# A change to a kernel

A Trainium2 kernel in raw Bass. Each change is traced through the code before it is run; then its result is given, and at the end why.

## The inputs

From the reference program:

~~~python
D_MODEL = 1024
BATCH = 1
SEQ = 512
DEPTH = 1
GRID_W = 64
CTX_LEN = 256
N_HEADS = 8
N_KV_HEADS = 2
HEAD_DIM = 64
WINDOW = 128
BLOCK = 128
ROPE_BASE = 10000.0
M_HEADS = 4
M_DIM = 128
CHUNK = 128
CONV_W = 3
ATT_WIDTH = N_HEADS * HEAD_DIM
KV_WIDTH = N_KV_HEADS * HEAD_DIM
M_WIDTH = M_HEADS * M_DIM
MIX_WIDTH = ATT_WIDTH + M_WIDTH
IN_SPLITS = (ATT_WIDTH, KV_WIDTH, KV_WIDTH, M_WIDTH, M_WIDTH, M_WIDTH, M_WIDTH, 4 * M_HEADS)
IN_COLS = sum(IN_SPLITS)
N_EXPERTS = 16
EXPERT_FF = 512
CAPACITY = 2
EPS = 1e-6
NEG = -1e30
f32 = jnp.float32
DEPTH_2 = 2
A_HEADS = 8
IDX_HEADS = 4
IDX_DIM = 64
TOPK_MAX = 256
B_HEADS = 4
B_VDIM = 2 * HEAD_DIM
D_A = A_HEADS * HEAD_DIM
D_B = B_HEADS * B_VDIM
FFN_HIDDEN = -(-8 * D_MODEL // (3 * 256)) * 256
ROPE_THETA = 10000.0
DENSE_Q_BLOCK = 128
SPARSE_Q_BLOCK = 32
POS_OFFSET_MAX = 4096
D_IN = sum(IN_WIDTHS)
_drawn_inputs = setup_inputs
def setup_inputs(seed=0):
    out = dict(first_inputs(seed))
    for name, value in second_inputs(seed + 1).items():
        if name != "x":
            out[name + "_2"] = value
    return out
def setup_inputs(seed=0):
    import zlib
    import numpy as np
    out = dict(_drawn_inputs(seed))
    spreads = {}
    factors = {'norm1_w': 6.505,
     'norm2_w': 5.445,
     'q_norm_w': 8.0,
     'k_norm_w': 8.0,
     'sink': 8.0,
     'mlstm_norm_w': 5.97,
     'a_q_norm_2': 8.0,
     'a_k_norm_2': 8.0,
     'idx_k_norm_2': 5.566,
     'b_q_norm_2': 5.604,
     'b_k_norm_2': 6.222,
     'b_subln_2': 12.657,
     'ffn_norm_2': 2.829}
    for name, (base, spread) in spreads.items():
        noise = np.random.default_rng([zlib.crc32(name.encode()), seed]).standard_normal(out[name].shape)
        drawn = base * np.exp(spread * noise) if base else spread * noise
        out[name] = __import__('jax').numpy.asarray(drawn.astype(out[name].dtype))
    for name, factor in factors.items():
        out[name] = (out[name] * factor).astype(out[name].dtype)
    return out
~~~

## The kernel

This version passes the check below. Parts that the changes do not touch are left out, as marked.

~~~python
import numpy as np
import concourse.bass as bass
from concourse import mybir
from contextlib import ExitStack
F32 = mybir.dt.float32
F32R = mybir.dt.float32r
I32 = mybir.dt.int32
ALU = mybir.AluOpType
ACT = mybir.ActivationFunctionType
X = mybir.AxisListType.X
NEG = -1e30
EPS = 1e-6
# ... lines 13 to 47 left out
class Nothing:
    def op(self, *args, **kw):
# ... lines 50 to 56 stand in the diff
    def up(self, ins, *events):
        self.n += 1
        ins.then_inc(self.sem, 1)
        for e in events:
            if self.counted:
                assert self.at[e] >= self.n, e
            else:
                self.at[e] = self.n
        return (self.sem, self.n)
    def __getitem__(self, event):
        return (self.sem, self.at[event] if self.counted else self.at.get(event, 0))
# ... lines 68 to 75 left out
class Queue:
    def __init__(self, e):
        self.e, self.met = e, {}
    def wait_ge(self, sem, value):
        if self.met.get(sem.name, 0) < value:
            self.e.wait_ge(sem, value)
            self.met[sem.name] = value
class Banks:
    def __init__(self, T, first=0, n=8, shared=None):
        self.T, self.i, self.first, self.n = T, 0, first, n
        self.held, self.emptied = (shared.held, shared.emptied) if shared else (set(), [[] for _ in range(8)])
    def one(self):
        b = self.i % self.n
        while self.first + b in self.held:
            b = (b + 1) % self.n
        self.i = b + 1
        self.held.add(self.first + b)
        return self.first + b
# ... lines 94 to 100 left out
    def clear(self, *banks):
        for b in banks:
            for signal, event in self.emptied[b]:
                self.T.wait_ge(*signal[event])
    def give(self, b, *events):
        self.held.discard(b)
        self.emptied[b] = events
# ... lines 108 to 110 left out
def body(nc, d, out, ctx):
    def sb(name, shape, dt=F32):
        return ctx.enter_context(nc.sbuf_tensor(name, shape, dt))
    def sem(name):
        return ctx.enter_context(nc.semaphore(name))
    PS = ctx.enter_context(nc.psum_tensor("PS", [128, 4096], F32))
    def ps(b, n=512, m=128):
        return PS[0:m, 512 * b:512 * b + n]
    kept = CST["tokens"][0]
    cst = sb("cst", [128, kept])
    def C(name, a=0, b=None, p=128, p0=0):
        o, w = CST[name]
        return cst[p0:p, o + a:o + (w if b is None else b)]
    ident = C("ident")
    XT = sb("XT", [128, 8, 512])
# ... lines 126 to 131 left out
    sb("halves", [128, 8192])
    OPH = nc.alloc_sbuf_tensor_at("OPH", [128, 8, 512], F32R, offset=hx)
    OPL = nc.alloc_sbuf_tensor_at("OPL", [128, 8, 512], F32R, offset=hx + 16384)
# ... lines 135 to 141 stand in the diff
    RC2 = sb("RC2", [128, 4, 64])
    RS2 = sb("RS2", [128, 4, 64])
    CO = sb("CO", [128, 4, 40])
    AC8 = sb("AC8", [128, 2, 64])
    DN = sb("DN", [128, 2, 16])
    pos = sb("pos", [128, 4], I32)
    NRAW, NHL, NRX = 4, 3, 7
# ... lines 149 to 152 left out
    def mem(name, at, n, dt=F32):
        return nc.alloc_sbuf_tensor_at(name, [128, n], dt, offset=base + 4 * at)
# ... lines 155 to 157 left out
    FM, RX, RT = mem("FM", 0, 10752), mem("RX", 10752, 6144), mem("RT", 16896, 4096, F32R)
    RXS = [RX[:, 1024 * i:1024 * i + 1024] for i in range(6)] + [mem("RX6", 29184, 1024)[:, :]]
    RO, RH = mem("RO", 20992, 4096, F32R), mem("RH", 25088, 4096, F32R)
    MY = mem("MY", 20992, 8192, F32R)
    AL = mem("AL", 6144, 24756)
    MR, MQ = mem("MR", 6144, 8192, F32R), mem("MQ", 26016, 1024)
# ... lines 164 to 169 stand in the diff
        after, gain = None, None
    seq = []
    slot_of = [None] * (NRAW + NRX)
# ... lines 173 to 175 left out
    def plan(w, per, ncols, split, wide=False, pad=None, own=None, pool=False, at=None, place=None):
        first = len(seq)
        for k0 in range(0, w.shape[0] // 128, per):
# ... lines 179 to 213 left out
    def plan_row(w, ncols, pool=False):
        return plan(w, 2 if ncols > 256 else 4, ncols, True, pool=pool)
    def plan_col(w, pool=False):
        return [plan(w[:, n0:n0 + 256], 4, 256, True, pool=pool) for n0 in range(0, w.shape[1], 256)]
    J = {}
# ... lines 219 to 244 left out
    J["mod"] += [mod_rest[0:8], mod_rest[8:16]]
    J["out"] = [[plan(d["w_out"][0][512 * x:512 * x + 512, n0:n0 + 256], 4, 256, True, pool=(x == 0 and n0 < 768))[0]
# ... lines 247 to 277 stand in the diff
        J["upa", l] = plan_col(d["w_up_a_2"][l])
        J["out2", l] = plan_col(d["w_out_2"][l])
# ... lines 280 to 285 left out
    def signal(name):
        signals.append(Signal(sem(name)))
        return signals[-1]
# ... lines 289 to 294 stand in the diff
    scored, weighed = signal("scored"), signal("weighed")
    summed = signal("summed")
    copy_v, copy_a = signal("copy_v"), signal("copy_a")
    copied = Either(copy_v, copy_a)
    set_v, set_a = signal("set_v"), signal("set_a")
    sq, root, rstd = signal("sq"), signal("root"), signal("rstd")
    squares = signal("squares")
    scaled, nhi, nlo = signal("scaled"), signal("nhi"), signal("nlo")
# ... lines 303 to 308 left out
    added = signal("added")
    moe_v, moe_a = signal("moe_v"), signal("moe_a")
# ... lines 311 to 361 left out
    RSTR = SM[:, 356:360]
# ... lines 363 to 369 left out
    AC = SM[:, 300:324].rearrange("p (a k) -> p a k", a=3)
# ... lines 371 to 457 left out
    def programs(T, V, A, G, Y):
        B = Banks(T)
        D = Banks(T, 3, 4, B)
        PB = places
# ... lines 462 to 468 left out
        def act_hi(upto):
            while nxt["hi"] < min(upto, end["hi"]):
                q = seq[nxt["hi"]]
                nxt["hi"] += 1
                if not q.split:
                    continue
                A.wait_ge(wsem[q.slot], q.loaded)
                if q.half_before:
                    A.wait_ge(*prod["w", q.half_before.i])
                if q.pad:
                    A.wait_ge(*zero_p["hi", q.i])
                    h, s = widen(q, q.hi), widen(q, q.raw)
                    if q.gain:
                        A.wait_ge(*set_v["ac", "modB"])
                    for k in range(8):
                        hi.up(A.e.activation(h[:, k], s[:, k], ACT.Copy, scale=q.gain(k) if q.gain else 1.0), ("k", q.i, k),
                              *([("w", q.i)] if k == 7 else []))
                else:
                    hi.up(A.e.activation(q.fhi, q.flat, ACT.Copy), ("w", q.i))
        def dve_lo(upto):
            while nxt["lo_v"] < min(upto, end["lo_v"]):
                q = seq[nxt["lo_v"]]
                nxt["lo_v"] += 1
                if not q.split or q.pool:
                    continue
                if q.pad:
                    V.wait_ge(*zero_p["lo", q.i])
                    h, l, s = widen(q, q.hi), widen(q, q.lo), widen(q, q.raw)
                    for k in range(8):
                        V.wait_ge(*hi["k", q.i, k])
                        ends = [("w", q.i)] if k == 7 else []
                        if q.gain:
                            lo_v.up(V.e.scalar_tensor_tensor(l[:, k], s[:, k], q.gain(k), h[:, k].bitcast(F32),
                                                             ALU.mult, ALU.subtract), *ends)
                        else:
                            lo_v.up(V.e.tensor_tensor(l[:, k], s[:, k], h[:, k].bitcast(F32), ALU.subtract), *ends)
                else:
                    V.wait_ge(*hi["w", q.i])
                    lo_v.up(V.e.tensor_tensor(q.flo, q.flat, q.fhi.bitcast(F32), ALU.subtract), ("w", q.i))
# ... lines 508 to 517 left out
                    zero_p.up(G.e.tensor_copy(q.hi, zero), ("hi", q.i))
# ... lines 519 to 522 left out
        def take(i):
            q = seq[i]
            if q.split:
                T.wait_ge(*hi["w", i])
                T.wait_ge(*lo["w", i])
            else:
                T.wait_ge(wsem[q.slot], q.loaded)
            return q
# ... lines 531 to 534 left out
        def pe_rows(key, pieces, lhs, tiles, ncols, operand, emptied, after, between=lambda n: None):
# ... lines 536 to 556 left out
        def pe_cols(key, columns, rhs, N, operand, emptied, after):
            for c, pieces in enumerate(columns):
                bs = [B.one(), B.one()]
                K = sum(seq[i].kc for i in pieces)
# ... lines 561 to 581 left out
        def pe_sum(st, k, SQ, N):
            if k == 0:
                PB[st] = B.one()
                B.clear(PB[st])
            T.wait_ge(*sq[st, k])
            summed.up(T.e.matmul(ps(PB[st], N), C("ones"), SQ[:, k % SQ.shape[1], 0:N], start=(k == 0), stop=(k == 7)), (st, k))
            if k == 7:
                B.give(PB[st], (root, st))
# ... lines 590 to 597 left out
        def dve_rstd(st, N, R_):
            V.wait_ge(*root[st])
            rstd.up(V.e.reciprocal(R_[:, 0:N], R_[:, 0:N]), st)
        def dve_norm(nm, dst, src, N, by, shift, R_, TMP, between=lambda s: None):
# ... lines 602 to 618 left out
        def act_norm(nm, dst, N, shift, TMP, between=lambda k: None):
# ... lines 620 to 717 left out
                row_v.up(V.e.tensor_copy(o[:, :, 1, :], o[:, :, 0, :]), (r, "rows"))
# ... lines 719 to 721 left out
                row_v.up(V.e.tensor_copy(o[:, 320:384], o[:, 256:320]), (r, "rows"))
# ... lines 723 to 981 left out
        SHIFT = {"x1": lambda k: mod[:, 0, k, 0:1], "c1": lambda k: mod[:, 0, k, 1:2], "x2": lambda k: mod[:, 3, k, 0:1]}
        BY = {"x1": lambda k: AC[:, 0, k:k + 1], "c1": lambda k: AC[:, 1, k:k + 1], "x2": lambda k: AC[:, 2, k:k + 1]}
# ... lines 984 to 1232 left out
        def pe_block_turned(name, src, tidied, ring=B):
# ... lines 1234 to 1245 left out
        def dve_block_split(name, low, high, gain=None):
# ... lines 1247 to 1459 left out
        def rows(dr, ap, a=0, n=1):
# ... lines 1461 to 1516 left out
            step(V.e.tensor_tensor(aarg, mcol, mlast, ALU.subtract), "rows")
# ... lines 1518 to 1529 left out
        HN = in_(AR1, 16776, 1056).rearrange("p (d h e) -> p d h e", d=2, h=4)
# ... lines 1531 to 1606 left out
                    prod.up(T.e.matmul(ps(b2), C("ident", 32 * dr + h, 32 * dr + h + 1, 36).to_broadcast([36, 128]), MM,
                                       start=True, stop=True), ("mb", dr, h))
# ... lines 1609 to 1736 left out
        def dve_cells():
# ... lines 1738 to 1779 left out
            for n in range(11):
                if n < 8:
# ... lines 1782 to 1786 left out
                    hn, dn = HN[:, dr, :, 0:129], DN[:, dr, :]
# ... lines 1788 to 1837 left out
        def raw_halves(k):
            if k < 4:
                return OPH[:, k, :], OPL[:, k, :]
            return RT[:, 1024 * (k - 4):1024 * (k - 4) + 512], RT[:, 1024 * (k - 4) + 512:1024 * (k - 4) + 1024]
        def act_gained(nm, m):
            if nm == "x2":
                nhi.up(A.e.activation(raw_halves(m)[0], XT[:, m, :], ACT.Copy), (nm, m))
            else:
                nhi.up(A.e.activation(OPH[:, m, :], XT[:, m, :], ACT.Copy, scale=vc(nm[0], 8 * nm[1] + m)), (nm, m))
        def dve_gained(nm, m):
            V.wait_ge(*nhi[nm, m])
            if nm == "x2":
                high, low = raw_halves(m)
# ... lines 1851 to 1854 left out
        def act_square_added(key, m, SQ):
            if m >= 2:
                A.wait_ge(*squares[key, m - 1])
            sq.up(A.e.activation(SQ[:, min(m, 1), :], XT[:, m, :], ACT.Square), (key, m))
        def dve_square_added(key, m, SQ):
            if m > 1:
                V.wait_ge(*squares[key, m - 1])
            V.wait_ge(*sq[key, m])
            squares.up(V.e.tensor_tensor(SQ[:, 0, :], SQ[:, 0, :], SQ[:, 1, :], ALU.add), (key, m))
        def pe_sum_added(key, SQ):
            PB[key] = B.one()
            B.clear(PB[key])
            T.wait_ge(*squares[key, 6])
            T.e.matmul(ps(PB[key]), C("ones"), SQ[:, 0, :], start=True, stop=False)
# ... lines 1869 to 1880 left out
        def act_add_cols(key, columns, SQ, stat, nm=None):
            for c, pieces in enumerate(columns):
                for i in pieces:
                    act_hi(i + 3)
                if stat:
                    for m in (2 * c, 2 * c + 1):
                        A.wait_ge(*added[key, m])
# ... lines 1888 to 1892 left out
        def pe_add_cols(key, columns, rhs, operand, SQ, stat, also=lambda m: None):
            def after(m):
# ... lines 1895 to 1906 left out
            mm = mm3(ps(PB["router"]), (q.hi[:, k, :], q.lo[:, k, :]), raw_halves(k), k == 0, k == 7)
# ... lines 1908 to 1910 left out
        def pe_router_bias():
            q = seq[J["router"][0]]
            T.wait_ge(wsem[q.slot], q.loaded)
# ... lines 1914 to 1917 left out
                mm = T.e.matmul(ps(b, 16), SHIFT["x2"](k).to_broadcast([128, 128]), q.raw[:, k, :], start=(k == 0), stop=(k == 7))
# ... lines 1919 to 1937 left out
        def pool_out():
            G.wait_ge(*prod["cell", 7])
            pool_lo(J["router"][0] + 1)
        def summed_up(l):
            return {"x2": "out", 0: "moe", 1: ("ffo", 0, 1)}[l]
        def pe_root_rows(l):
            T.wait_ge(*root[summed_up(l)])
            b = B.one()
            B.clear(b)
            for t in range(4):
                mm = T.e.transpose(ps(b)[:, t:t + 1], RST[0:1, 128 * t:128 * t + 128], ident[0:1, 0:1])
# ... lines 1949 to 1955 stand in the diff
        sm = in_(FM, 8448, 16)
        GC, OF = in_(FM, 8464, 8), in_(FM, 8472, 8)
        AFX = mem("AFX", 8480, 192, F32R)[:, :].rearrange("p (t g a) -> p t g a", t=4, g=8)
        A16 = [in_(FM, 512 * i, 512)[0:16, :] for i in range(2)]
        T16 = in_(FM, 1024, 128)[0:16, :]
# ... lines 1961 to 2064 stand in the diff
        def pe_gate_up(g):
            PB["gu", g] = (B.one(), B.one())
            B.clear(*PB["gu", g])
# ... lines 2068 to 2078 stand in the diff
            B.give(PB["gu", g][1], (moe_v, ("act", g)))
        def pe_act_turned(g):
            T.wait_ge(*moe_v["act", g])
# ... lines 2082 to 2100 left out
        def pe_down(g):
            b = B.two()
# ... lines 2103 to 2117 stand in the diff
            g0, g1 = BACK[part]
            for g in range(g0, g1):
                T.wait_ge(*moe_v["oht", g])
            for m in ms:
                b = B.one()
                B.clear(b)
                for g in range(g0, g1):
                    T.wait_ge(*moe_v["y", g, m // 4])
# ... lines 2126 to 2131 left out
        def pe_moe():
# ... lines 2133 to 2142 left out
            T.wait_ge(*moe_v["aff"])
            b = B.one()
            B.clear(b)
            for t in range(4):
                mm = T.e.transpose(PS[0:16, 512 * b + 128 * t:512 * b + 128 * t + 128], AFF[:, t, :], ident)
# ... lines 2148 to 2155 stand in the diff
            for q in range(4):
                mm = T.e.transpose(ps(b)[:, 16 * q:16 * q + 16], A16[1][:, 128 * q:128 * q + 128], ident[0:16, 0:16])
# ... lines 2158 to 2160 left out
            T.wait_ge(*moe_v["mk"])
# ... lines 2162 to 2164 left out
            for r in range(3):
                mm = T.e.matmul(ps(b, 64)[:, 16 * r + 16:64].rearrange("p (t e) -> p t e", e=16), C("ones"),
                                MK[:, r, :].unsqueeze(1).to_broadcast([128, 3 - r, 16]), start=False, stop=(r == 2))
# ... lines 2168 to 2189 stand in the diff
                    pe_down(s - 1)
                if s < 8:
                    pe_act_turned(s)
            pe_back(4, range(0, 4))
        def pe_moe_last(n):
# ... lines 2195 to 2215 stand in the diff
                    A.wait_ge(*prod["gu", s, 0])
# ... lines 2217 to 2246 stand in the diff
            end["lo_v"] = J["idx", 0][0]
            V.wait_ge(*turned["rows", "x2"])
            V.wait_ge(*rstd.up(V.e.reciprocal(RSTR, ps(PB["rows", "x2"], 4)), ("rows", "x2")))
            V.wait_ge(*prod["router bias"])
# ... lines 2251 to 2255 left out
            step(V.e.tensor_tensor(LG, LG, sm[:, 0:4].unsqueeze(2).to_broadcast([128, 4, 16]), ALU.subtract), "far")
            V.wait_ge(*moe_a["exp"])
# ... lines 2258 to 2266 stand in the diff
                t8 = T16[:, 8 * (r % 2):8 * (r % 2) + 8]
                step(V.e.max(t8, A16[r % 2]))
# ... lines 2269 to 2272 left out
            V.wait_ge(*prod["slot"])
            step(V.e.scalar_tensor_tensor(SL, ps(PB["slot"], 64).rearrange("p (t e) -> p t e", t=4), 1.0, MK, ALU.add, ALU.mult),
                 "slot")
            step(V.e.tensor_scalar(SL, SL, -1.0, None, ALU.add))
            def onehot(x, q):
                moe_v.up(V.e.tensor_tensor(
# ... lines 2279 to 2301 stand in the diff
                    dve_back(back_at[s])
                if s:
                    for n in range(2):
                        high, low = ye(s - 1, n)
                        V.wait_ge(*moe_a["y", s - 1, n])
                        moe_v.up(V.e.scalar_tensor_tensor(low, ps(PB["y", s - 1] + n), GC[:, s - 1:s], high.bitcast(F32),
                                                          ALU.mult, ALU.subtract), ("y", s - 1, n))
# ... lines 2309 to 2320 stand in the diff
        HEADS_BEST = [("head", i, h) for i in (1, 2, 3) for h in range(4)]
        HEADS_BEST += [("best", i, x) for i in (1, 2, 3) for x in range(16)]
# ... lines 2323 to 2325 left out
        def index(l, who):
            for what, i, x in HEADS_BEST:
                n = 128 * (i + 1)
                score = SCO[i - 1]
                if what == "head" and who == "pe":
# ... lines 2331 to 2333 left out
                    for t in range(i + 1):
                        T.wait_ge(*copied[("idx", l), t, "q"])
                        T.wait_ge(*copied[("idx", l), t, "k"])
# ... lines 2337 to 2359 left out
                elif what == "best" and who == "dve":
# ... lines 2361 to 2365 left out
                    V.wait_ge(*idx_v.up(V.e.match_replace(z, t8, a, -3.0e38)))
# ... lines 2367 to 2371 left out
            for _ in range(n):
                next(steps_, None)
# ... lines 2374 to 2380 stand in the diff
            elif n == 1:
                pe_root_rows(1)
# ... lines 2383 to 2407 left out
        def pe_row_tile(q, m, t, b, key, i):
# ... lines 2409 to 2411 left out
            ends = [("w", i)] if t == 3 else []
# ... lines 2413 to 2419 left out
        def act_rows2(l):
# ... lines 2421 to 2423 left out
            for t in range(4):
                p = ps(PB[("idx", l), t], 324)
                A.wait_ge(*prod[("idx", l), t])
# ... lines 2427 to 2432 left out
            for n in ("bq", "bk", "bv"):
                key = (n, l)
                r0_ = rope_no.get((key, 0))
                for m, i in enumerate(J[key]):
                    act_hi(i + 3)
                    if m == 3:
                        for t in range(4):
# ... lines 2440 to 2444 left out
                            elif t % 2:
                                copy_a.up(A.e.activation(row_value(key, t), ps(PB[key, t]), ACT.Copy,
                                                         scale=RSTR[:, t:t + 1]), (key, t))
# ... lines 2448 to 2452 left out
        def dve_rows2(l):
# ... lines 2454 to 2456 left out
            for t in range(4):
                p = ps(PB[("idx", l), t], 324)
                V.wait_ge(*prod[("idx", l), t])
                V.wait_ge(*rstd["rows", l])
                idx_v.up(V.e.tensor_scalar(IW[:, t, :], p[:, 320:324], RSTR[:, t:t + 1], 0.0625, ALU.mult, ALU.mult), ("iw", l, t))
                dve_rope(first + t)
# ... lines 2463 to 2468 stand in the diff
                r0_ = rope_no.get((key, 0))
                dve_table(("aq" if n == "bv" else n) + str(l), RC2[:, :, :], RS2[:, :, :])
# ... lines 2471 to 2535 left out
        def pe_between(l):
# ... lines 2537 to 2554 left out
            for g, pieces in enumerate(J["gate", l]):
                bs = [D.one(), D.one()]
                for n, i in enumerate(pieces):
                    q = take(i)
                    for j in range(2):
# ... lines 2560 to 2566 left out
                        ends = [("w", i)] if j else []
# ... lines 2568 to 2610 left out
        def act_between(l):
            first = rope_no[("aq", l), 0]
            for y in range(UPB0 + 20):
# ... lines 2614 to 2632 left out
                if at:
# ... lines 2634 to 2636 left out
                    mix_a.up(A.e.activation(tile, tile, ACT.Tanh, scale=0.5,
                                            bias=vc("gb", 16 * l + 8 * (g % 2) + 2 * (g // 2) + j)), ("g", l, g, j))
# ... lines 2639 to 2960 left out
        def pe_ffn(l):
            for f, (c0, c1) in enumerate(PARTS):
                for c, both in enumerate(J["ffi", l, f]):
                    bs = [[B.one() for _ in range(2)] for _ in range(2)]
                    for x, pieces in enumerate(both):
                        for n, i in enumerate(pieces):
                            q = take(i)
                            for j in range(2):
# ... lines 2969 to 2975 left out
                                ends = [("w", i)] if j else []
# ... lines 2977 to 3008 left out
        def dve_ffn(l):
            dve_rstd(("out2", l), 512, RST)
            V.wait_ge(*rstd["out2", l])
# ... lines 3012 to 3036 left out
        def pe_result():
            for k in range(8):
                T.wait_ge(*added[("ffo", 1, 1), k])
# ... lines 3040 to 3080 left out
        def vector_engine():
# ... lines 3082 to 3084 left out
            dve_proj1()
            dve_att1()
            dve_cells()
# ... lines 3088 to 3094 stand in the diff
                dve_mix(l)
                dve_ffn(l)
# ... lines 3097 to 3107 left out
        def sync_engine():
            wide = False
            sync_tokens()
            for q in seq:
                if q.i == J["mv"][0]:
                    sync_setup()
                if q.before:
                    p = q.before
                    if p.split:
                        Y.wait_ge(*hi["w", p.i])
                        Y.wait_ge(*lo["w", p.i])
                        if p.gain:
                            Y.wait_ge(*prod["router bias"])
                    else:
# ... lines 3122 to 3129 stand in the diff
                    Y.e.dma_start(TOKENS[:, :], d["cst"][:, kept:]).then_inc(s_tokens, 16)
                Y.e.dma_start(q.raw, q.src.rearrange("(k p) n -> p k n", p=128)).then_inc(wsem[q.slot], 16)
            n = 0
            for t in range(4):
                for f in range(2):
                    Y.wait_ge(*copied["or", t, f])
# ... lines 3136 to 3138 left out
            Y.wait_ge(s_out, n)
# ... lines 3140 to 3169 left out
~~~

## The check

Each version is built for the chip and then run in the instruction-level simulator with its race detector on. The run must end, and the outputs must be finite and agree with the reference within bounds. A version can fail by a data race, a semaphore race, a deadlock, NaN or inf, wrong values, a read of memory that it has not written, or a refusal by the build. The simulator fills memory that was never written with NaN and refuses most reads of bytes that still belong to an earlier tile. The race detector takes semaphore waits and drains, with what follows from them, as order. Queue order serves between TensorE's matmuls and transposes, except in the row-tile case below; on another engine it does not order a compute instruction's write after an earlier compute instruction's read, whatever the distance. It also counts as data races, when nothing orders them, two engines on one PSUM bank and 32-partition quadrant, reads included; two matmuls from different row tiles of one tiling mode into one bank and quadrant; and two Pool instructions in which different Q7 cores both read or both write the same 16 partitions, the cores being counted from each operand's start partition. A wait on an engine's compute instruction covers its earlier compute instructions. Most reads of SBUF or PSUM bytes last written under another tensor's name are refused, padding included.

## Change 1, to the kernel above

~~~diff
--- before.py
+++ after.py
@@ -50,7 +50,7 @@
         return self
     wait_ge = then_inc = dma_start = matmul = transpose = activation = op
     tensor_copy = tensor_tensor = tensor_scalar = scalar_tensor_tensor = tensor_reduce = op
-    tensor_tensor_scan = tensor_tensor_reduce = reciprocal = memset = max = match_replace = op
+    tensor_tensor_scan = tensor_tensor_reduce = reciprocal = memset = max = match_replace = indirect_dma_start = op
 class Signal:
     def __init__(self, sem):
         self.sem, self.n, self.at, self.counted = sem, 0, {}, False
@@ -135,7 +135,8 @@
     XP = nc.alloc_sbuf_tensor_at("XP", [128, 8, 1024], F32, offset=hx)
     RST = sb("RST", [128, 512])
     RB = sb("RB", [128, 1288])
-    RSH = sb("RSH", [128, 8], F32R)
+    IDX = sb("IDX", [128, 8], mybir.dt.uint32)
+    XROWS = nc.dram_tensor("rows_dram", (512, 1024), F32, kind="Internal").ap()
     VT = sb("VT", [128, 256])
     MOD = sb("MOD", [128, 96])
     SM = sb("SM", [128, 512])
@@ -164,6 +165,10 @@
     FF, FR = mem("FF", 6144, 3072), mem("FR", 9216, 20480, F32R)
     ORM = mem("ORM", 6144, 4096)
     TOKENS = mem("TOKENS", 30208, 512)
+    XTOK = mem("XTOK", 25088, 4096)[:, :].rearrange("p (t f) -> p t f", t=4)
+    ONCE = mem("ONCE", 16896, 12288)
+    H3 = mem("H3", 18944, 1296, F32R)
+    LAST = [mem(f"LAST{m}", 20992 + 648 * m if m < 3 else 20240, 648)[:, :] for m in range(4)]
     def in_(t, o, n):
         return t[:, o:o + n]
     class Piece:
@@ -247,31 +252,39 @@
                  for n0 in range(0, 1024, 256)] for x in range(2)]
     J["router"] = plan(d["w_router"][0], 8, 16, True, pad=16, own=(RH[:, 0:1024], RH[:, 1024:2048]))
     seq[J["router"][0]].gain = lambda k: SM[:, 316 + k:317 + k]
-    EXTRA = {NRAW + NRX + j: i for j, i in enumerate((2, 3, 6, 7, 0, 1, 4, 5))}
-    EXTRA.update({2 * (NRAW + NRX) + 8 + j: i for j, i in enumerate((2, 3, 6, 7))})
-    made, places_x = [0], {}
-    def expert_piece(w):
-        x = EXTRA.get(made[0])
+    once = lambda j: ONCE[:, 1024 * j:1024 * j + 1024]
+    PLACES = [(XP[:, x, :], "out") for x in (2, 3, 6, 7)] + [(in_(FM, 6144 + 1024 * j, 1024), "out") for j in range(2)]
+    PLACES += [(XP[:, x, :], "router") for x in (0, 1, 4, 5)] + [(once(j), "router") for j in range(4)]
+    PLACES += [(once(j), "stored") for j in range(8, 12)] + [(once(j), "slots") for j in range(4, 8)]
+    made = [0]
+    def expert_piece(w, per, n):
+        j = made[0] - NRAW - NRX
         made[0] += 1
-        if x is None:
-            return plan(w, 2, 512, False, True)[0]
-        i = plan(w, 2, 512, False, True, at=XP[:, x, :], place=places_x.get(x))[0]
-        if x not in places_x:
-            seq[i].after = "rows" if x in (0, 1, 4, 5) else "out"
-        places_x[x] = seq[i].slot
+        if not 0 <= j < len(PLACES):
+            return plan(w, per, n, False, True)[0]
+        at, after = PLACES[j]
+        i = plan(w, per, n, False, True, at=at)[0]
+        seq[i].after = after
         return i
-    both = lambda w, g, k0, n0: [expert_piece(w[0, 2 * g + i, k0:k0 + 256, n0:n0 + 512]) for i in range(2)]
+    both = lambda w, g, k0, per: [expert_piece(w[0, 2 * g + i, k0:k0 + 128 * per, :], per, w.shape[3]) for i in range(2)]
     for g in range(9):
         if g < 8:
-            J["gu", g] = [[both(w, g, 256 * n, 0) for n in range(4)] for w in (d["w_gate"], d["w_up"])]
+            J["gu", g] = [[both(w, g, 256 * n, 2) for n in range(4)] for w in (d["w_gate"], d["w_up"])]
         if g:
-            J["dn", g - 1] = [[both(d["w_down"], g - 1, 256 * m, 512 * n) for m in range(2)] for n in range(2)]
+            J["dn", g - 1] = [both(d["w_down"], g - 1, 128 * k, 1) for k in range(4)]
     ROWS2 = (("idx", 1536, 324), ("bq", 1860, 512), ("bk", 2372, 512), ("bv", 2884, 512), ("aq", 0, 512),
              ("ak", 512, 512), ("av", 1024, 512))
     for l in range(2):
         w = d["w_in_2"][l]
         for name, n0, n in ROWS2:
-            J[name, l] = plan_row(w[:, n0:n0 + n], n, pool=True)
+            if (name, l) == ("idx", 0):
+                J[name, l] = []
+                for m in range(4):
+                    own = (H3[:, 0:648], H3[:, 648:1296]) if m == 3 else None
+                    J[name, l] += plan(w[256 * m:256 * m + 256, n0:n0 + n], 2, n, True, pool=True, at=LAST[m], own=own)
+                    seq[J[name, l][m]].after = "back"
+            else:
+                J[name, l] = plan_row(w[:, n0:n0 + n], n, pool=True)
         J["gate", l] = [plan(w[:, n0 + 1024 * x:n0 + 1024 * x + 256], 4, 256, True, pool=True)
                         for n0 in range(3396, 4420, 256) for x in range(2)]
         J["upb", l] = plan_col(d["w_up_b_2"][l], pool=True)
@@ -289,6 +302,7 @@
     wsem = [sem(f"raw{i}") for i in range(len(loads))]
     s_vr, s_c, s_rb, s_bg, s_x, s_cx, s_out = (sem("s_" + n) for n in ("vr", "c", "rb", "bg", "x", "cx", "out"))
     s_cc, s_id, s_tokens = sem("s_cc"), sem("s_id"), sem("s_tokens")
+    s_rows, s_slots = sem("s_rows"), [sem(f"s_slots{i}") for i in range(3)]
     hi, lo_v, lo_p, zero_p = signal("hi"), signal("lo_v"), signal("lo_p"), signal("zero_p")
     lo = Either(lo_v, lo_p)
     prod, turned = signal("prod"), signal("turned")
@@ -1949,7 +1963,8 @@
             PB["rows", l] = b
             turned.up(mm, ("rows", l))
             B.give(b, (rstd, ("rows", l)))
-        XG = in_(FM, 0, 8192).rearrange("p (k s) -> p k s", k=8)
+        XG = in_(FM, 0, 3072).rearrange("p (r k s) -> p r k s", r=3, k=8)
+        GX = in_(FM, 3072, 3072).rearrange("p (r f) -> p r f", r=3)
         OHT = RT[:, 0:2048].rearrange("p (g n) -> p g n", g=4)
         OH = RO[:, :].rearrange("p (t s) -> p t s", t=4)
         LG, AFF, MK, SL = (in_(FM, 8192 + 64 * i, 64).rearrange("p (t e) -> p t e", t=4) for i in range(4))
@@ -1961,104 +1976,104 @@
         LT = in_(FM, 4096, 512)[0:16, :]
         AG = in_(FM, 8704, 1024).rearrange("p (i n) -> p i n", i=2)
         AE = in_(FM, 9728, 1024).rearrange("p (i k n) -> p i k n", i=2, k=4)
-        SQM = in_(FM, 6144, 1024).rearrange("p (i n) -> p i n", i=2)
+        SQM = in_(FM, 6144, 1536).rearrange("p (i n) -> p i n", i=3)
         ae_copy = lambda g: "v" if g % 2 else "a"
         BACK = ((0, 2), (2, 4), (4, 6), (6, 7), (7, 8))
         part_of = {g: part for part, (g0, g1) in enumerate(BACK) for g in range(g0, g1)}
         back_at = {4: 0, 5: 1, 7: 2, 8: 3}
         turned_at = {3: (0, 1, 2, 3), 6: (4, 5), 7: (6, 7)}
-        def hrow(k):
-            return (RH if k < 4 else RT)[:, 1024 * (k % 4):1024 * (k % 4) + 1024].rearrange("p (a t n) -> p a t n", a=2, t=4)
         def ye(g, n):
             if g < 4:
                 return OPH[:, 2 * g + n, :], OPL[:, 2 * g + n, :]
             o = 2048 * (g - 4) + 512 * n
             return MY[:, o:o + 512], MY[:, o + 1024:o + 1536]
-        def pe_hrow(k):
-            for a, src in enumerate(raw_halves(k)):
+        def pe_token_rows():
+            for m in range(8):
+                T.wait_ge(*added["out", m])
+            for t in range(4):
+                for f in range(2):
+                    b = B.one()
+                    B.clear(b)
+                    for j in range(4):
+                        mm = T.e.transpose(ps(b)[:, 128 * j:128 * j + 128], XT[:, 4 * f + j, 128 * t:128 * t + 128], ident)
+                    PB["token rows", t, f] = b
+                    turned.up(mm, ("token rows", t, f))
+                    B.give(b, (copy_a, ("token rows", t, f)))
+        def act_token_rows():
+            A.wait_ge(*rstd["rows", "x2"])
+            for t in range(4):
+                for f in range(2):
+                    A.wait_ge(*turned["token rows", t, f])
+                    done = copy_a.up(A.e.activation(XTOK[:, t, 512 * f:512 * f + 512], ps(PB["token rows", t, f]), ACT.Copy,
+                                                    scale=RSTR[:, t:t + 1]), ("token rows", t, f))
+                A.wait_ge(*done)
+                A.e.dma_start(XROWS[128 * t:128 * t + 128, :], XTOK[:, t, :]).then_inc(s_rows, 16)
+        def pool_gathered(g):
+            G.wait_ge(*moe_v["index", g // 2])
+            if g >= 3:
+                G.wait_ge(*turned["xg", g - 3, 1])
+            G.e.indirect_dma_start(GX[:, g % 3, :], None, XROWS[:, :],
+                                   bass.IndirectOffsetOnAxis(ap=IDX[:, g:g + 1], axis=0)).then_inc(s_slots[g % 3], 16)
+        def pe_gathered(g):
+            T.wait_ge(s_slots[g % 3], 16 * (g // 3 + 1))
+            for h in range(2):
                 b = B.one()
                 B.clear(b)
-                for q in range(4):
-                    mm = T.e.transpose(ps(b)[:, 128 * q:128 * q + 128], src[:, 128 * q:128 * q + 128].bitcast(F32), ident)
-                PB["hr", k, a] = b
-                turned.up(mm, ("hr", k, a))
-                B.give(b, (copy_a, ("hr", k, a)))
-        def pe_gather(k, x):
-            b = B.one()
-            B.clear(b)
-            for a in range(2):
-                T.wait_ge(*copy_a["hr", k, a])
-            T.wait_ge(*moe_v["oh", x, 3])
-            for q in range(4):
-                for a in range(2):
-                    mm = T.e.matmul(ps(b, 256), hrow(k)[:, a, q, :], OH[:, q, 256 * x:256 * x + 256],
-                                    start=(q == 0 and a == 0), stop=(q == 3 and a == 1))
-            PB["xg", k, x] = b
-            prod.up(mm, ("xg", k, x))
-            B.give(b, (moe_v, ("xg", k, x)))
-        BEHIND = {1: 1, 2: 2, 3: 3}
-        def pe_gather_root(x):
-            T.wait_ge(*rstd["slots"])
-            T.wait_ge(*moe_v["oh", x, 3])
-            b = B.one()
-            B.clear(b)
-            for q in range(4):
-                for a in range(2):
-                    mm = T.e.matmul(ps(b, 256), RSH[:, 4 * a + q:4 * a + q + 1].to_broadcast([128, 128]),
-                                    OH[:, q, 256 * x:256 * x + 256], start=(q == 0 and a == 0), stop=(q == 3 and a == 1))
-            PB["rg", x] = b
-            prod.up(mm, ("rg", x))
-            B.give(b, (copy_a, ("rg", x)))
-        RG = RST[:, :].rearrange("p (i n) -> p i n", i=2)
-        def act_gathered(x):
-            A.wait_ge(*prod["rg", x])
-            if x >= 2:
-                A.wait_ge(*moe_v["xg", 7, x - 2])
-            copy_a.up(A.e.activation(RG[:, x % 2, :], ps(PB["rg", x], 256), ACT.Copy), ("rg", x))
-            for k in range(8):
-                o = XG[:, k, 256 * x:256 * x + 256]
-                A.wait_ge(*moe_v["xg", k, x])
-                copy_a.up(A.e.activation(o, o, ACT.Identity, bias=SHIFT["x2"](k)), ("xg", k, x))
-        def dve_gathered(x, between=lambda k: None):
-            V.wait_ge(*copy_a["rg", x])
-            for k in range(8):
-                V.wait_ge(*prod["xg", k, x])
-                moe_v.up(V.e.scalar_tensor_tensor(XG[:, k, 256 * x:256 * x + 256], ps(PB["xg", k, x], 256), BY["x2"](k),
-                                                  RG[:, x % 2, :], ALU.mult, ALU.mult), ("xg", k, x))
-                between(k)
-        def pe_slots():
+                for j in range(4):
+                    mm = T.e.transpose(ps(b)[:, 128 * j:128 * j + 128], GX[:, g % 3, 512 * h + 128 * j:512 * h + 128 * j + 128], ident)
+                PB["xg", g, h] = b
+                turned.up(mm, ("xg", g, h))
+                B.give(b, (copied, ("xg", g, h)))
+        def act_gathered(g):
+            A.wait_ge(*turned["xg", g, 0])
+            if g >= 3:
+                A.wait_ge(*prod["gu", g - 3, 1])
+            for k in range(4):
+                copy_a.up(A.e.activation(XG[:, g % 3, k, :], ps(PB["xg", g, 0])[:, 128 * k:128 * k + 128], ACT.Identity,
+                                         bias=SHIFT["x2"](k), scale=BY["x2"](k)), *([("xg", g, 0)] if k == 3 else []))
+        def dve_gathered(g):
+            V.wait_ge(*turned["xg", g, 1])
+            if g >= 3:
+                V.wait_ge(*prod["gu", g - 3, 1])
+            for k in range(4, 8):
+                copy_v.up(V.e.tensor_scalar(XG[:, g % 3, k, :], ps(PB["xg", g, 1])[:, 128 * k - 512:128 * k - 384],
+                                            BY["x2"](k), SHIFT["x2"](k), ALU.mult, ALU.add), *([("xg", g, 1)] if k == 7 else []))
+        def pe_slots(x):
             b = B.one()
             B.clear(b)
             T.wait_ge(*moe_v["affinities"])
-            for g in range(8):
-                T.wait_ge(*moe_v["oh", g // 2, 3])
+            T.wait_ge(*moe_v["oh", x, 3])
+            for j in range(2):
+                g = 2 * x + j
                 for q in range(4):
-                    mm = T.e.matmul(ps(b)[:, 6 * g:6 * g + 6], OH[:, q, 128 * g:128 * g + 128], AFX[:, q, g, :],
+                    mm = T.e.matmul(ps(b)[:, 6 * j:6 * j + 6], OH[:, q, 128 * g:128 * g + 128], AFX[:, q, g, :],
                                     start=(q == 0), stop=(q == 3))
-            PB["slots"] = b
-            prod.up(mm, "slots")
-            B.give(b, (moe_v, "slots"))
+            PB["slots", x] = b
+            prod.up(mm, ("slots", x))
+            B.give(b, (moe_v, ("slots", x)))
         def dve_affinities():
             A3 = AFF.rearrange("p t (g a) -> p t g a", a=2)
             V.wait_ge(*moe_v.up(V.e.tensor_scalar(AFX[:, :, :, 0:2], A3, 1.0, None, ALU.mult)))
             moe_v.up(V.e.tensor_tensor(AFX[:, :, :, 2:4], A3, AFX[:, :, :, 0:2].bitcast(F32), ALU.subtract))
             moe_v.up(V.e.tensor_copy(AFX[:, :, :, 4:6], C("token").unsqueeze(2).unsqueeze(3).to_broadcast([128, 4, 8, 2])),
                      "affinities")
-        def dve_slots():
-            V.wait_ge(*prod["slots"])
-            p6 = ps(PB["slots"], 48).rearrange("p (g a) -> p g a", a=6)
-            V.wait_ge(*moe_v.up(V.e.tensor_copy(OF, p6[:, :, 4]), "of"))
+        def dve_slots(x):
+            V.wait_ge(*prod["slots", x])
+            p6 = ps(PB["slots", x], 12).rearrange("p (g a) -> p g a", a=6)
+            c = slice(2 * x, 2 * x + 2)
+            moe_v.up(V.e.tensor_copy(IDX[:, c], p6[:, :, 4]), ("index", x))
+            moe_v.up(V.e.tensor_copy(OF[:, c], p6[:, :, 4]))
             for i in range(2):
                 h = slice(64 * i, 64 * i + 64)
-                moe_v.up(V.e.tensor_copy(GC[h], p6[h, :, i]), ("high gates", i))
-            V.wait_ge(*moe_v["high gates", 1])
+                t = moe_v.up(V.e.tensor_copy(GC[h, c], p6[h, :, i]))
+            V.wait_ge(*t)
             for i in range(2):
                 h = slice(64 * i, 64 * i + 64)
-                moe_v.up(V.e.tensor_tensor(GC[h], GC[h], p6[h, :, 2 + i], ALU.add), *(["slots"] if i else []))
+                t = moe_v.up(V.e.tensor_tensor(GC[h, c], GC[h, c], p6[h, :, 2 + i], ALU.add), *([("slots", x)] if i else []))
+            V.wait_ge(*t)
         def dve_onehot_turned(g):
             if g < 4:
                 V.wait_ge(s_tokens, 16)
-                V.wait_ge(*prod["xg", 7, 3])
             else:
                 V.wait_ge(*prod[("moe", part_of[g - 4]), 7])
             moe_v.up(V.e.tensor_scalar(OHT[:, g % 4, :], TOKENS[:, :], OF[:, g:g + 1], None, ALU.is_equal), ("oht", g))
@@ -2068,11 +2083,12 @@
             for j in range(2):
                 b = PB["gu", g][j]
                 for n, pieces in enumerate(J["gu", g][j]):
+                    if j == 0 and n in (0, 2):
+                        T.wait_ge(*copied["xg", g, n // 2])
                     qs = [take(p) for p in pieces]
                     for k in range(2):
                         for i, q in enumerate(qs):
-                            s0 = 64 * (2 * g + i)
-                            mm = T.e.matmul(PS[64 * i:64 * i + 64, 512 * b:512 * b + 512], XG[:, 2 * n + k, s0:s0 + 64],
+                            mm = T.e.matmul(PS[64 * i:64 * i + 64, 512 * b:512 * b + 512], XG[:, g % 3, 2 * n + k, 64 * i:64 * i + 64],
                                             q.raw[:, k, :], start=(n == 0 and k == 0), stop=(n == 3 and k == 1))
                     prod.up(mm, *[("w", p) for p in pieces], *([("gu", g, j)] if n == 3 else []))
             B.give(PB["gu", g][0], (moe_a, ("silu", g)))
@@ -2103,15 +2119,18 @@
             PB["y", g] = b
             B.clear(b, b + 1)
             T.wait_ge(*copied["ae", g])
-            for n in range(2):
-                o = 512 * (b + n)
-                for m, pieces in enumerate(J["dn", g][n]):
-                    qs = [take(p) for p in pieces]
-                    for k in range(2):
-                        for i, q in enumerate(qs):
-                            mm = T.e.matmul(PS[64 * i:64 * i + 64, o:o + 512], AE[:, g % 2, 2 * m + k, 64 * i:64 * i + 64],
-                                            q.raw[:, k, :], start=(m == 0 and k == 0), stop=(m == 1 and k == 1))
-                    prod.up(mm, *[("w", p) for p in pieces], *([("y", g, n)] if m == 1 else []))
+            for k, pieces in enumerate(J["dn", g]):
+                qs = [take(p) for p in pieces]
+                for n in range(2):
+                    o = 512 * (b + n)
+                    for i, q in enumerate(qs):
+                        mm = T.e.matmul(PS[64 * i:64 * i + 64, o:o + 512], AE[:, g % 2, k, 64 * i:64 * i + 64],
+                                        q.raw[:, 0, 512 * n:512 * n + 512], start=(k == 0), stop=(k == 3))
+                    ends = [("w", p) for p in pieces] if n else []
+                    if k == 3:
+                        ends.append(("y", g, n))
+                    if ends:
+                        prod.up(mm, *ends)
             for n in range(2):
                 B.give(b + n, (moe_v, ("y", g, n)))
         def pe_back(part, ms):
@@ -2148,8 +2167,7 @@
             PB["aff"] = b
             turned.up(mm, "aff")
             B.give(b, (moe_v, "aff16"))
-            for k in range(8):
-                pe_hrow(k)
+            pe_token_rows()
             T.wait_ge(*moe_v["mask"])
             b = B.one()
             B.clear(b)
@@ -2168,22 +2186,14 @@
             PB["slot"] = b
             prod.up(mm, "slot")
             B.give(b, (moe_v, "slot"))
-            pe_gather_root(0)
-            for k in range(8):
-                pe_gather(k, 0)
+            for x in range(4):
+                pe_slots(x)
+            pe_gathered(0)
             for s in range(9):
-                if s in (0, 2, 4, 6):
-                    for k in range(8):
-                        T.wait_ge(*copy_a["xg", k, s // 2])
                 if s < 8:
                     pe_gate_up(s)
-                if s < 4:
-                    if s:
-                        pe_gather_root(BEHIND[s])
-                        for k in range(8):
-                            pe_gather(k, BEHIND[s])
-                    else:
-                        pe_slots()
+                if s < 7:
+                    pe_gathered(s + 1)
                 if s in back_at:
                     pe_back(back_at[s], range(8))
                 if s:
@@ -2195,21 +2205,33 @@
             if n < 2:
                 pe_back(4, range(4 + 2 * n, 6 + 2 * n))
             elif n == 2:
-                pe_sum_added("moe", SQM)
-                pe_sum("moe", 7, SQM, 512)
+                PB["moe"] = B.one()
+                B.clear(PB["moe"])
+                T.wait_ge(*squares["moe", 6])
+                T.e.matmul(ps(PB["moe"]), C("ones"), SQM[:, 0, :], start=True, stop=False)
+                T.wait_ge(*sq["moe", 7])
+                summed.up(T.e.matmul(ps(PB["moe"]), C("ones"), SQM[:, square_at(7), :], start=False, stop=True), ("moe", 7))
+                B.give(PB["moe"], (root, "moe"))
             else:
                 pe_root_rows(0)
+        def square_at(m):
+            return 0 if m == 0 else 1 + m % 2
+        def act_moe_square(m):
+            if m >= 3:
+                A.wait_ge(*squares["moe", m - 2])
+            sq.up(A.e.activation(SQM[:, square_at(m), :], XT[:, m, :], ACT.Square), ("moe", m))
+        def dve_moe_square(m):
+            V.wait_ge(*sq["moe", m])
+            if m > 1:
+                V.wait_ge(*squares["moe", m - 1])
+            squares.up(V.e.tensor_tensor(SQM[:, 0, :], SQM[:, 0, :], SQM[:, square_at(m), :], ALU.add), ("moe", m))
         def act_moe():
             end["hi"] = J["idx", 0][0]
             A.wait_ge(*prod["router"])
             moe_a.up(A.e.activation(LT, ps(PB["router"], 512, 16), ACT.Copy), "logits")
             A.wait_ge(*moe_v["far"])
             moe_a.up(A.e.activation(LG, LG, ACT.Exp), "exp")
-            for k in range(8):
-                for a in range(2):
-                    A.wait_ge(*turned["hr", k, a])
-                    copy_a.up(A.e.activation(hrow(k)[:, a].rearrange("p t n -> p (t n)"), ps(PB["hr", k, a]), ACT.Copy),
-                              ("hr", k, a))
+            act_token_rows()
             act_gathered(0)
             for s in range(9):
                 if s < 8:
@@ -2217,30 +2239,32 @@
                     if s >= 2:
                         A.wait_ge(*turned["ae", s - 2])
                     moe_a.up(A.e.activation(AG[:, s % 2, :], ps(PB["gu", s][0]), ACT.Silu), ("silu", s))
-                if s < 4:
-                    if s:
-                        act_gathered(BEHIND[s])
+                if s < 7:
+                    act_gathered(s + 1)
                 if s:
                     act_out_of(s - 1)
                 if s < 8:
                     copy_act("a", s)
-            A.wait_ge(*prod["gu", 7, 1])
             end["hi"] = len(seq)
-            act_hi(J["idx", 0][0] + 3)
-            for m in range(8):
-                A.wait_ge(*added[("moe", 4), m])
-                act_gained(("an", 0), m)
-                act_square_added("moe", m, SQM)
+            for m in range(9):
+                if m < 4:
+                    act_hi(J["idx", 0][m] + 1)
+                if m < 8:
+                    A.wait_ge(*added[("moe", 4), m])
+                    act_gained(("an", 0), m)
+                if m:
+                    act_moe_square(m - 1)
             act_root("moe", 512, RST)
         def act_out_of(g):
-            A.wait_ge(*moe_v["slots"])
-            if g >= 4:
-                A.wait_ge(*prod["xg", 7, 3])
+            A.wait_ge(*moe_v["slots", g // 2])
             for n in range(2):
                 A.wait_ge(*prod["y", g, n])
                 moe_a.up(A.e.activation(ye(g, n)[0], ps(PB["y", g] + n), ACT.Copy, scale=GC[:, g:g + 1]), ("y", g, n))
         def pool_moe():
             end["lo_p"] = J["idx", 0][0]
+            G.wait_ge(s_rows, 64)
+            for g in range(8):
+                pool_gathered(g)
         def dve_moe():
             def step(ins, *events):
                 V.wait_ge(*moe_v.up(ins, *events))
@@ -2258,9 +2282,7 @@
             step(V.e.tensor_reduce(sm[:, 4:8], LG, X, ALU.add))
             step(V.e.reciprocal(sm[:, 8:12], sm[:, 4:8]))
             step(V.e.tensor_tensor(AFF, LG, sm[:, 8:12].unsqueeze(2).to_broadcast([128, 4, 16]), ALU.mult), "aff")
-            t = rstd.up(V.e.tensor_scalar(RSH[:, 0:4], RSTR, 1.0, None, ALU.mult))
-            V.wait_ge(*t)
-            rstd.up(V.e.tensor_tensor(RSH[:, 4:8], RSTR, RSH[:, 0:4].bitcast(F32), ALU.subtract), "slots")
+            dve_affinities()
             V.wait_ge(*turned["aff"])
             step(V.e.tensor_copy(A16[0], PS[0:16, 512 * PB["aff"]:512 * PB["aff"] + 512]), "aff16")
             for r in range(8):
@@ -2279,23 +2301,20 @@
                     OH[:, q, 256 * x:256 * x + 256].rearrange("p (e s) -> p e s", e=4),
                     C("iota").unsqueeze(1).to_broadcast([128, 4, 64]),
                     SL[:, q, 4 * x:4 * x + 4].unsqueeze(2).to_broadcast([128, 4, 64]), ALU.is_equal), ("oh", x, q))
-            for q in range(4):
-                onehot(0, q)
-            dve_gathered(0, lambda k: onehot(1, k // 2) if k % 2 else None)
-            for x in (2, 3):
+            for x in range(4):
                 for q in range(4):
                     onehot(x, q)
-            dve_affinities()
+                if x:
+                    dve_slots(x - 1)
+            dve_slots(3)
+            dve_gathered(0)
             for s in range(9):
                 if s < 8:
                     V.wait_ge(*moe_a["silu", s])
                     V.wait_ge(*prod["gu", s, 1])
                     moe_v.up(V.e.tensor_tensor(AG[:, s % 2, :], AG[:, s % 2, :], ps(PB["gu", s][1]), ALU.mult), ("act", s))
-                if s < 4:
-                    if s:
-                        dve_gathered(BEHIND[s])
-                    else:
-                        dve_slots()
+                if s < 7:
+                    dve_gathered(s + 1)
                 for g in turned_at.get(s, ()):
                     dve_onehot_turned(g)
                 if s in back_at:
@@ -2309,12 +2328,13 @@
                 if s < 8:
                     copy_act("v", s)
             for m in range(8):
-                if m >= 2:
-                    dve_square_added("moe", m - 1, SQM)
                 dve_add(("moe", 4), m, lambda m: mod[:, 5, m, 0:1])
                 if m:
                     dve_gained(("an", 0), m - 1)
+                if m >= 3:
+                    dve_moe_square(m - 2)
             dve_gained(("an", 0), 7)
+            dve_moe_square(6)
         def dve_back(part):
             for m in range(8):
                 dve_add(("moe", part), m, lambda m: mod[:, 5, m, 0:1])
@@ -2374,7 +2394,6 @@
         def dve_rstd_rows(l):
             V.wait_ge(*turned["rows", l])
             rstd.up(V.e.reciprocal(RSTR, ps(PB["rows", l], 4)), ("rows", l))
-            dve_rstd(summed_up(l), 512, RST)
         def pe_ffn_last(n):
             if n == 0:
                 pe_sum(summed_up(1), 7, SQ5, 512)
@@ -2463,6 +2482,7 @@
                 if t:
                     dve_rope_end(first + t - 1)
             dve_rope_end(first + 3)
+            dve_rstd(summed_up(l), 512, RST)
             index_ = index(l, "dve")
             for n in ("bq", "bk", "bv"):
                 key = (n, l)
@@ -3088,7 +3108,6 @@
             dve_out()
             dve_moe()
             end["lo_v"] = len(seq)
-            dve_lo(J["idx", 0][0] + 3)
             for l in range(2):
                 index_ = dve_rows2(l)
                 dve_att2(l, index_)
@@ -3122,8 +3141,14 @@
                         Y.wait_ge(*prod["w", p.i])
                 elif q.after == "out":
                     Y.wait_ge(*prod["out", 7])
-                elif q.after == "rows":
-                    Y.wait_ge(*turned["hr", 3, 1])
+                elif q.after == "router":
+                    Y.wait_ge(*prod["router"])
+                elif q.after == "stored":
+                    Y.wait_ge(s_rows, 64)
+                elif q.after == "slots":
+                    Y.wait_ge(*prod["slots", 3])
+                elif q.after == "back":
+                    Y.wait_ge(*prod[("moe", 2), 7])
                 elif NRAW <= q.slot < NRAW + NRX and not wide:
                     Y.wait_ge(*prod["w", J["out"][1][0]])
                     wide = True
~~~

### Trace

1. The diff in order.
 - `Nothing` gains `indirect_dma_start`.
 - `RSH` goes; `IDX` [128,8] uint32 and internal DRAM `rows_dram` (512,1024) come.
 - New overlays on `base`: `XTOK` 25088..29184, `ONCE` 16896..29184, `H3` 18944..20240, `LAST` 20992+648m and 20240..20888.
 - Expert pieces go through `PLACES`; down pieces become one 128-row by 1024-column piece; `idx,0` gets four own places.
 - Semaphores `s_rows` and `s_slots[3]` are added.
 - `XG` becomes three slots at FM 0..3072, `GX` three at 3072..6144, `SQM` three at 6144..7680.
 - Token rows are transposed, stored to DRAM, and gathered by Pool; slots are computed per x.
 - `dve_rstd(summed_up(l))` moves into `dve_rows2`; `dve_lo` before the layers goes; Sync gets new `after` cases.

2. Names against bytes. `XTOK`, `ONCE`, `LAST` and `H3` are separate tensors laid over `RT`, `RO`, `RH`, `RX` and `MY`. Is each written under its own name before being read? `XTOK` is filled by the activations in `act_token_rows` for every t and f, then read by the DMA of row t. `ONCE` and `LAST` are filled by Sync loads: `take` waits on those of `ONCE`, `act_hi` on those of `LAST`. `H3` is filled by the widened or plain high copy. `GX` is filled by the gather. All close by name, provided no other name writes the bytes between.

3. Overlap of `ONCE` with live tensors. `once(j)` is 16896+1024j. Pieces 0..3 cover 16896..20992, which is `RT`. They load after `prod["router"]`. `RT` holds `raw_halves(4..7)`, last read by the router matmuls, since `pe_hrow` is gone; closes. Pieces 4..7 cover 20992..25088, which is `RO` holding `OH`. They wait on `prod["slots",3]`, the last reader of `OH`; closes. Pieces 8..11 cover 25088..29184, `RH` and `XTOK`. They wait for `s_rows` 64, all four stores done. The router halves in `RH` were read by the router matmul, which precedes; closes.

4. Is `OHT` = `RT[:,0:2048]`, 16896..18944, written over `once(0)` and `once(1)` still being read? `dve_onehot_turned(0..3)` runs at s=3, after the act of s=3, which waits on `prod["gu",3,1]`. The piece counts decide. Per g, gu has 2*4*2=16 pieces and dn has 4*2=8. The order is gu0 (0..15), gu1 (16..31), dn0 (32..39), gu2 (40..55), dn1 (56..63), gu3 (64..79), dn2. Offset is NRAW+NRX=11, and there are 6+4+4+4+4=22 `PLACES`, so j=0..21 are pieces 11..32. `once(0..3)` are j=10..13, pieces 21..24, in gu1. `once(8..11)` are pieces 25..28, in gu1. `once(4..7)` are pieces 29..32: three of gu1 and the first of dn0. At s=3 gu1 is finished. dn0 piece 32 is at `once(7)`, 24064..25088.

5. `MY` 20992.. is written by `ye(4..7)`: `ye(4,0)` starts at o=0, and `act_out_of(4)` runs at s=5 after `prod["y",4,0]`, past dn0. `ye(5)` reaches 20992+2048 and up to 29184 for g=7. `LAST[0..2]`, 20992..22936, is loaded after `prod[("moe",2),7]`, the part for groups 4 and 5, i.e. the last reader of `MY` for those. `ye(4)` covers o 0..2048, 20992..23040, so LAST 0..2 lie inside it; part 2 is (4,6), whose last matmul is m=7; closes. `LAST[3]` 20240..20888 lies in `RT` beyond 18944, with `OHT` only 16896..18944. `once(3)` covers 19968..20992 and was read in gu1; closes. `H3` 18944..20240 is written by `act_hi` after the raw load; closes against `once(2..3)`.

6. Are these fp32r operands? `ONCE` is F32 and the down and gate matmuls used `q.raw` with F32 `AE` and `XG`; `XP` was F32 likewise. `H3` F32R is the high half, as `own` elsewhere. `MY`, F32R, is another name but its bytes are rewritten.

7. `PLACES` at FM 6144..8192, "out": loads after `prod["out",7]`. What lives in FM there? `SQM` 6144 is written late. j=4,5 are pieces 15 and 16: gu0 and gu1. `LG` begins at 8192. `A16` are 0..1024, `T16` 1024..1152, `LT` 4096..4608. Was FM 6144..8192 an operand of the out phase at that time? `XG` took FM 0..8192 in the earlier version but was written only after the softmax. `AL` starts at base 6144 and `RX` at 10752; out-phase lines are partly left out, so whether another tensor in 6144..8192 is alive after `prod["out",7]` (`OR`/squares) rests on unseen lines.

8. `XG` and `A16`. `XG[:,0,0:8]` slot 0 is FM 0..1024, the bytes of `A16`. `act_gathered(0)` writes there after `turned["xg",0,0]`. That follows the gather, `moe_v["index",0]`, `prod["slots",0]`, one-hots, `SL`, and so the mask reading `A16[1]`. PE transposes of `A16` precede on its queue. `XG` slot 1 is 1024..2048 over `T16`; closed the same way. `GX` slot 1 is 4096..5120 over `LT`: `LT` is read by PE transposes before the softmax; Pool's gather 1 follows `moe_v["index",0]`; closes.

9. Gather ring. Does `s_slots[g%3]` get two increments outstanding? Gather g waits `turned["xg",g-3,1]`, which follows PE's wait on `s_slots` at its earlier value. Values run 16, 32, 48 on slot 0 for g=0,3,6. `turned["xg",g-3,1]` also frees `GX`. `XG` slot reuse waits `prod["gu",g-3,1]`; `copied` is an `Either` over copy_v and copy_a, key ("xg",g,0) from ACT and ("xg",g,1) from DVE. `pe_gate_up` waits at n=0 and n=2 for j=0. n=0 uses k=0,1; n=1 k=2,3, half 0; n=2,3 half 1; closes.

10. Slots order and PE deadlock. `pe_slots(0..3)` each take one bank. DVE: onehot 0, onehot 1, `dve_slots(0)`, and so on; PE slots(x) waits `oh,x,3`. Banks: `B.clear` waits for the events of the bank's previous user, earlier in either queue. PE token rows take 8 banks, each emptied by ACT after `rstd["rows","x2"]`. DVE emits that early in `dve_moe`, after `turned["rows","x2"]`. Where is that in PE order? `pe_token_rows` is after the "aff" transpose, which needs `RSTR` already; closes. Eight token-row banks plus ACT stand between "aff" and the mask: DVE waits only for `turned["aff"]`; closes.

11. Sync order. Loads are issued in seq order. Piece 25 waits `s_rows` 64, issued by ACT, which needs nothing from later loads; ACT needs `end["hi"]` only. Piece 29 waits `prod["slots",3]`: DVE up to `dve_slots(2)`, PE, neither using expert pieces. `TOKENS` loads once on Sync, after `prod["w", J["out"][1][0]]`; `dve_onehot_turned` waits 16 at s=3. `TOKENS` 30208..30720 is clear of `ONCE`. `LAST` loads wait for `("moe",2),7`, pe_back at s=7; later ring pieces in seq come after `idx,0`, whose users come later; expert pieces all precede them; closes. `LAST[0]` is dn7-independent.

12. Semaphore `s_rows`: four ACT DMAs each add 16, and waits are for 64, the full total; closes. DRAM read after write is ordered by that wait.

13. ACT reads `copy_a` `done` before its DMA; `B.give` for token rows uses copy_a. `act_gathered(0)` bias and scale read `AC` and `mod`, set before: `BY["x2"]` was written for the router's gain.

14. `dve_slots`: `tensor_copy` fp32 PSUM to uint32 `IDX` [128,2] is legal on VectorE. Half partition slices `GC[h,c]` with `p6[h,:,i]`, start 0 and 64. `dve_gathered` scalar operands both fp32. Empty slots: an unfilled slot gives token 0, in bounds, with gate 0. `GC` and `OF` are written by column, read after waits: DVE reading `OF` at s=3 follows `V.wait_ge(*t)` after it.

15. `SQM` ring. sq m at place 1+m%2, m=0 at 0. `act_moe_square(m)` for m≥3 waits `squares[m-2]`, the reader of that place. m=2 goes to place 1, m=1 to place 2; closes. DVE adds m=1..6; PE reads sum and m=7 at place 2, freed by squares 5. FM 6144.. was read by expert pieces in gu0 and gu1; ACT is ordered by `added[("moe",4),m]`; closes.

16. ACT/DVE cross-wait in the tail: DVE m=3 runs `dve_add`, `dve_gained(2)`, `dve_moe_square(1)`. ACT at m=2 does gained(2), square(1). At m=4, square(3) waits squares[1], given in DVE m=3; closes. `act_hi(J[idx][m]+1)` waits the loads of `LAST`, after part 2 at s=7; closes. The lower half for idx uses `pool=True`, now in Pool after `end["lo_p"]`; the removed `dve_lo` covered only split pieces with pool false, of which idx has none. The `RST` reciprocal moves after the `idx` loop but before `bq`; its `rstd` count is in program order with `RSTR` earlier.

17. Forecast: nothing printed breaks order. The riskiest access is `ONCE` over `OH`, closed by `Y.wait_ge(*prod["slots", 3])`; the residue is FM 6144..8192 after `prod["out", 7]`, resting on unseen lines.

Verdict before the run: it passes the check (chance of passing: 66 in 100).

### Result

The version passed the check. It also gave the right result on a Trainium2 chip.

## Why change 1 passed

A near version failed with a data race:

~~~text
RaceCondition: Single-core race (core 0)
WRITE(OPL_50) without proper synchronization with prior op READ(XP_51) which is Pool instruction #89, but this WRITE is only synchronized with Pool instructions through #80.
Prior Instruction I-18969 :  PL TensorTensor wait:S[hi]>=47 out=[dt.float32r@WLO_53_set+1024:[[3072, 128], [1, 648]]] in=[dt.float32@XP_51_set+4096:[[8192, 128], [1, 648]], dt.float32@WHI_52_set+1024:[[3072, 128], [1, 648]]] op=AluOpType.subtract  update:S[lo_p]++1
[cut]
~~~

From that version to this one:

~~~diff
--- before.py
+++ after.py
@@ -169,4 +169,5 @@
     ONCE = mem("ONCE", 16896, 12288)
     H3 = mem("H3", 18944, 1296, F32R)
+    LAST = [mem(f"LAST{m}", 20992 + 648 * m if m < 3 else 20240, 648)[:, :] for m in range(4)]
     def in_(t, o, n):
         return t[:, o:o + n]
@@ -281,5 +282,5 @@
                 for m in range(4):
                     own = (H3[:, 0:648], H3[:, 648:1296]) if m == 3 else None
-                    J[name, l] += plan(w[256 * m:256 * m + 256, n0:n0 + n], 2, n, True, pool=True, at=XP[:, 4 + m, :], own=own)
+                    J[name, l] += plan(w[256 * m:256 * m + 256, n0:n0 + n], 2, n, True, pool=True, at=LAST[m], own=own)
                     seq[J[name, l][m]].after = "back"
             else:
@@ -3148,5 +3149,5 @@
                     Y.wait_ge(*prod["slots", 3])
                 elif q.after == "back":
-                    Y.wait_ge(*prod[("moe", 1), 7])
+                    Y.wait_ge(*prod[("moe", 2), 7])
                 elif NRAW <= q.slot < NRAW + NRX and not wide:
                     Y.wait_ge(*prod["w", J["out"][1][0]])
~~~

The place most likely to break was where the four `("idx", 0)` raw pieces land. `XP` and `OPH` both start at `hx`, and `OPL` starts at `hx + 16384` bytes, so `XP[:, 4:8]` is exactly `OPL`.

The near version loaded those pieces with `at=XP[:, 4 + m, :]`. Pool subtracts the high half from them while the tail also runs `dve_gained(("an", 0), ...)`. The message names the pair: a write of `OPL_50` against Pool instruction #89, which reads `XP_51` at +4096 in runs of 648, the first piece. The write was synchronized with Pool only through #80. The writer is likely `dve_gained`; its write lines are left out. The checker's message supplies the deciding rule: a write needs order after an earlier read on another engine.

This version uses `at=LAST[m]`. `LAST[0..2]` is 20992..22936 and `LAST[3]` is 20240..20888, both away from `hx`, so `OPL` can be written while Pool reads. The new bytes bring their own hazard: `LAST[0..2]` lies inside `ye(4, n)`, 20992..23040. `BACK[2]` is `(4, 6)`, so `Y.wait_ge(*prod[("moe", 2), 7])` holds the load until the last matmul over groups 4 and 5. Keeping the old `("moe", 1)` wait with the new place is not run.

The trace in hindsight. The forecast was right. Step 5 decided it: it places `LAST[0..2]` inside `ye(4)` and closes that with `("moe",2),7`. No step tests `XP` against the later writes of `OPH` and `OPL`, the hazard the near run met.

False steps: 2, which lists `RX` among the tensors laid over: `RX` is 10752..16896 and `RX6` 29184..30208, while the new tensors lie within 16896..29184. 2, "`H3` is filled by the widened or plain high copy", 5, "`H3` 18944..20240 is written by `act_hi`", and 6, "`H3` F32R is the high half": `H3[:,0:648]` is high, `H3[:,648:1296]` low, and the low half is Pool's, by `pool=True`. 11, "ACT needs `end["hi"]` only": it also waits for `prod["router"]`, `moe_v["far"]`, `rstd["rows", "x2"]` and `turned["token rows", t, f]`. 11, "DVE up to `dve_slots(2)`", if that is meant to include it: `prod["slots",3]` needs `onehot(3, 3)`, which follows `dve_slots(1)` and precedes `dve_slots(2)`.

Step 7's doubt about FM 6144..8192 rested on left-out lines; the pass settles it for the simulator, and the chip's result was right.

To carry over. When a weight load is given a place under another tensor's bytes, check both sides: the last read of the old tenant before the load, and every later write to those bytes against the engine that still reads the loaded piece.
